# A change to a kernel

A Trainium2 kernel in raw Bass. Each change is traced through the code before it is run; then its result is given, and at the end why.

## The inputs

From the reference program:

~~~python
D_MODEL = 2048
BATCH = 1
SEQ = 256
DEPTH = 2
DEC_BATCH = 1
DEC_SEQ = 64
PAST_LEN = 128
CHUNK = 64
N_META = 16
ROPE_THETA = 10000.0
EPS = 1e-6
Q_BLOCK = 128
N_AB = (DEPTH + 1) // 2
N_CD = DEPTH // 2
A_HEADS = 8
A_KV_HEADS = 2
A_HEAD_DIM = D_MODEL // 2 // A_HEADS
IDX_HEADS = 16
IDX_DIM = 64
TOPK_MAX = 256
B_HEADS = 8
B_Q_RANK = D_MODEL // 4
B_KV_RANK = D_MODEL // 8
B_NOPE = 128
B_ROPE = 64
B_V = D_MODEL // 2 // B_HEADS
C_WIDTH = D_MODEL // 2
C_BLOCKS = 8
C_BLOCK = C_WIDTH // C_BLOCKS
CONV_W = 4
RG_C = 8.0
D_HEADS = 4
D_KDIM = D_MODEL // 2 // D_HEADS
D_VDIM = 256
D_FF = 4 * D_MODEL
AB_SPLITS = [A_HEADS * A_HEAD_DIM, A_KV_HEADS * A_HEAD_DIM, A_KV_HEADS * A_HEAD_DIM,
             IDX_HEADS * IDX_DIM, IDX_DIM, IDX_HEADS, B_Q_RANK, B_KV_RANK, B_ROPE]
AB_IN = sum(AB_SPLITS)
AB_OUT = A_HEADS * A_HEAD_DIM + B_HEADS * B_V
CD_SPLITS = [C_WIDTH, C_WIDTH, D_HEADS * D_KDIM, D_HEADS * D_KDIM, D_HEADS * D_VDIM, D_HEADS * D_VDIM]
~~~

The reference program's inputs, by name, type and shape:

~~~text
x_prompt: float32 [1, 256, 2048]
x_sample: float32 [1, 64, 2048]
cache_a_k: float32 [1, 1, 128, 2, 128]
cache_a_v: float32 [1, 1, 128, 2, 128]
cache_a_kidx: float32 [1, 1, 128, 64]
cache_b_latent: float32 [1, 1, 128, 256]
cache_b_krope: float32 [1, 1, 128, 64]
state_c_conv: float32 [1, 1, 3, 1024]
state_c_h: float32 [1, 1, 1024]
state_d_s: float32 [1, 1, 4, 256, 256]
meta_tokens: float32 [16, 2048]
norm_mix: float32 [2, 2048]
norm_mlp: float32 [2, 2048]
ab_w_in: float32 [1, 2048, 3472]
ab_w_out: float32 [1, 2048, 2048]
a_q_norm: float32 [1, 128]
a_k_norm: float32 [1, 128]
b_q_lat_norm: float32 [1, 512]
b_w_uq: float32 [1, 512, 1536]
b_kv_lat_norm: float32 [1, 256]
b_w_ukv: float32 [1, 256, 2048]
b_qn_norm: float32 [1, 128]
b_qr_norm: float32 [1, 64]
b_kn_norm: float32 [1, 128]
b_kr_norm: float32 [1, 64]
cd_w_in: float32 [1, 2048, 6144]
cd_w_out: float32 [1, 2048, 2048]
c_conv_w: float32 [1, 4, 1024]
c_conv_b: float32 [1, 1024]
c_gate_a_w: float32 [1, 8, 128, 128]
c_gate_a_b: float32 [1, 1024]
c_gate_x_w: float32 [1, 8, 128, 128]
c_gate_x_b: float32 [1, 1024]
c_lambda: float32 [1, 1024]
d_out_norm: float32 [1, 256]
mlp_w_up: float32 [2, 2048, 8192]
mlp_w_down: float32 [2, 8192, 2048]
~~~

## The kernel

This version passes the check below. Parts that the changes do not touch are left out, as marked.

~~~python
from contextlib import ExitStack
import numpy as np
import concourse.bass as bass
from concourse import mybir
F32 = mybir.dt.float32
F32R = mybir.dt.float32r
ACT = mybir.ActivationFunctionType
ALU = mybir.AluOpType
P = 128
D = 2048
KT = D // P
NS_TOK, NMETA, SEQ = 64, 16, 256
TP = NMETA + SEQ
T = NS_TOK + TP
PAST = 128
KEYS = PAST + T
CHUNK = 64
EPS = 1e-6
UNIT = 1024
CU = 8
NR = 4
U_ABIN, N_ABIN = 0, 7
U_UQ = U_ABIN + CU * N_ABIN
U_KN = U_UQ + 6
U_V = U_KN + 2
U_ABOUT = U_V + 2
U_MLP0 = U_ABOUT + 4 * CU
U_CDIN, N_CDIN = U_MLP0 + 32 * CU, 12
GATE_CHUNKS, GATE_AT = (2, 3, 4, 5), 6
U_CDOUT = U_CDIN + N_CDIN * CU + len(GATE_CHUNKS)
U_MLP1 = U_CDOUT + 4 * CU
N_UNITS = U_MLP1 + 32 * CU
G_ABIN = 0
G_ABOUT = G_ABIN + N_ABIN
G_MLP0 = G_ABOUT + 4
G_CDIN = G_MLP0 + 32
G_CDOUT = G_CDIN + N_CDIN
G_MLP1 = G_CDOUT + 4
G_END = G_MLP1 + 32
KA, KK, WI, QI, CKV, VA, CQ, QA = 0, 2, 3, 4, 12, 14, 16, 20
CX, CG, DK, DQ, DV, DG = 0, 8, 16, 24, 32, 40
def cd_chunk(c):
    return U_CDIN + CU * c + sum(g < c for g in GATE_CHUNKS), CU + (c in GATE_CHUNKS)
QT = [(0, 0, 208), (80, 128, 336), (208, 128, 464)]
SEG = [0, 208, 416, 752]
QN = [(0, 80), (80, 208), (208, 336)]
KTILE = [(0, 128), (128, 208), (208, 336), (336, 464)]
TT = [(0, 80), (80, 208), (208, 336)]
SAMPLE = slice(NMETA, NMETA + NS_TOK)
I0, O0 = (NMETA, 80, 208), (0, 320, 576)
NPT = 704
TOPK_S, TOPK_P = (PAST + NS_TOK) // 4, SEQ // 4
NEG, TAKEN = -1e30, -3e38
GAIN = {}
# ... lines 55 to 59 left out
    GAIN[_name] = _n
    _n += _w
NGAIN = _n
GAMMA = [1.0 - 2.0 ** (-5.0 - h) for h in range(4)]
def at(i, per, c):
    if i is None:
        return c
    return i * per + c
class Chain:
    def __init__(self, eng, sem):
        self.eng, self.sem, self.n = eng, sem, 0
    def mark(self, ins):
        ins.then_inc(self.sem, 1)
        self.n += 1
        return self.n
    def need(self, n):
        self.eng.wait_ge(self.sem, n)
    def link(self, ins):
        self.need(self.mark(ins))
def build(nc, x_in, wstream, gains_in, cst_in, tabs_in, adm_in, ret_in, decq_in,
# ... lines 80 to 82 left out
    with ctx:
        def sem(name):
            return ctx.enter_context(nc.semaphore(name))
        base, end = 16512, 229344
        cur = [base]
        def keep(name, shape, dt=F32):
            t = nc.alloc_sbuf_tensor_at(name, shape, dt, offset=cur[0])
            cur[0] += int(np.prod(shape[1:])) * 4
            cur[0] = (cur[0] + 31) // 32 * 32
            return t
        def place(name, shape, offset, dt=F32):
            size = int(np.prod(shape[1:])) * 4
            assert offset % 32 == 0 and offset + size <= end, (name, offset, size, end)
            return nc.alloc_sbuf_tensor_at(name, shape, dt, offset=offset)
        TB = T * 4
# ... lines 98 to 105 left out
        gains = keep("gains", [P, NGAIN])
# ... lines 107 to 117 left out
        A = cur[0]
# ... lines 119 to 127 left out
        sdq = place("sdq", [P, T], A + 14 * TB)
        sqq = place("sqq", [P, 12, T], A + 20 * TB)
        rbq = place("rbq", [P, 4, T], A + 24 * TB)
        sdk = place("sdk", [P, KEYS], A + 28 * TB)
        B = A + 2 * KT * TB
# ... lines 133 to 136 left out
        C = B + 28 * TB
# ... lines 138 to 142 left out
        W = C3 + 2 * KEYS * 4
# ... lines 144 to 153 left out
        V = W + 9 * 1024 + 4096 + 3072
# ... lines 155 to 192 left out
        PS = ctx.enter_context(nc.psum_tensor("PS", [P, 8, 512], F32))
        def gcol(name, i=0, rows=slice(0, P)):
            c = GAIN[name] + i
            return gains[rows, c:c + 1]
        stage_full = [sem(f"stage_full{i}") for i in range(NR)]
        hi_ready = sem("hi_ready")
# ... lines 199 to 210 left out
        dchain, pchain = sem("dchain"), sem("pchain")
        hh_ready, hl_ready, hsq_done = sem("hh_ready"), sem("hl_ready"), sem("hsq_done")
        latsq, latms, latsd, lat_ready, lath_ready, latl_ready = (
            sem("latsq"), sem("latms"), sem("latsd"), sem("lat_ready"), sem("lath_ready"),
            sem("latl_ready"))
        va_psum, tok_copied = sem("va_psum"), sem("tok_copied")
        k_sq, k_ms, k_psum, k_sd, k_rinv, k_turned = (sem("k_sq"), sem("k_ms"), sem("k_psum"), sem("k_sd"),
                                                      sem("k_rinv"), sem("k_turned"))
        qi_turned = sem("qi_turned")
        qa_sq, qa_ms, qa_sd, qa_rinv, qa_bc, qa_turned = (
            sem("qa_sq"), sem("qa_ms"), sem("qa_sd"), sem("qa_rinv"), sem("qa_bc"), sem("qa_turned"))
        qb_sq, qb_ms, qb_sd, qb_rinv, qb_bc, qb_turned = (
            sem("qb_sq"), sem("qb_ms"), sem("qb_sd"), sem("qb_rinv"), sem("qb_bc"), sem("qb_turned"))
        kn_raw, kn_sq, kn_ms, kn_sd, kn_rinv, kn_bc, kn_turned = (
            sem("kn_raw"), sem("kn_sq"), sem("kn_ms"), sem("kn_sd"), sem("kn_rinv"), sem("kn_bc"), sem("kn_turned"))
        kpad_ready, pair_ready = sem("kpad_ready"), sem("pair_ready")
        idx_psum, relu_ready, idx_added, bias_ready = (sem("idx_psum"), sem("relu_ready"),
                                                       sem("idx_added"), sem("bias_ready"))
        qkv_evac = sem("qkv_evac")
        sc_psum, smax, p_ready, pn_ready = sem("sc_psum"), sem("smax"), sem("p_ready"), sem("pn_ready")
        pt_psum, pta_ready, ptb_ready = sem("pt_psum"), sem("pta_ready"), sem("ptb_ready")
        o_psum, moh_ready, mol_ready = sem("o_psum"), sem("moh_ready"), sem("mol_ready")
        out_s = sem("out_s")
        tab2_in, cx_in, cx_copied, conv_outs = sem("tab2_in"), sem("cx_in"), sem("cx_copied"), sem("conv_outs")
        clast_ready, exp_ready, tanh_ready, asq_ready, w_ready = (
            sem("clast_ready"), sem("exp_ready"), sem("tanh_ready"), sem("asq_ready"), sem("w_ready"))
        cx_zero = sem("cx_zero")
        xc_ready, xch_ready, xcl_ready = sem("xc_ready"), sem("xch_ready"), sem("xcl_ready")
        gate_ready = sem("gate_ready")
        sqrt_ready, igx_ready, scan_done = sem("sqrt_ready"), sem("igx_ready"), sem("scan_done")
        gelu_in, gelu_sig = sem("gelu_in"), sem("gelu_sig")
# ... lines 242 to 257 left out
        def halves(k):
            cs = (ALL, LIVE)[k // 2]
            t0 = (DK, DQ)[k // 2] + 4 * (k % 2)
            v = z2[:, t0:t0 + 4, :].rearrange("p (h e) t -> p h e t", e=2)
            cosb, sinb = (tab[:, i, cs].unsqueeze(1).to_broadcast([P, 2, cs.stop - cs.start]) for i in range(2))
            return v[:, :, 0, cs], v[:, :, 1, cs], cosb, sinb, rr[:, :, :, cs]
        X_FINAL = [0, G_MLP0, G_CDIN, G_MLP1]
        NORM_G = [G_ABIN, G_MLP0, G_CDIN, G_MLP1]
        X_PIECES = [(t, t + 1) for t in range(4)] + [(t, t + 2) for t in range(4, KT, 2)]
        ALL, LIVE = slice(0, T), slice(NMETA, T)
        COLS = [ALL, ALL, ALL, LIVE]
        MOVES = ((slice(0, NS_TOK), SAMPLE), (slice(NS_TOK, NS_TOK + NMETA), slice(0, NMETA)),
                 (slice(NMETA + NS_TOK, T),) * 2)
        CD_COLS = [ALL, ALL, LIVE, LIVE, ALL, ALL, LIVE, LIVE, ALL, ALL, LIVE, LIVE]
        def SB(n):
            return 4 * (1 - NORM_G[n] % 2) + 3
        IDX_AT = [(3, 4), (3, 5), (3, 6)] + [(4, k) for k in range(1, 6)]
        @block.sync
        def _(sp):
            def x_piece(i):
                a, b = X_PIECES[i]
                sp.dma_start(x[:, a:b], x_in[:, a:b]).then_inc(x_in_s[i], 16)
# ... lines 280 to 304 left out
        def _(act):
            def split(u, i=None, per=0):
                s = u % NR
                act.wait_ge(stage_full[s], at(i, 16 * per // NR, 16 * (u // NR + 1)))
                if u >= NR:
                    act.wait_ge(unit_done, at(i, per, u - NR + 1))
                act.activation(w_hi[:, s, :], stage[:, s, :], ACT.Copy).then_inc(hi_ready, 1)
            def step(u0, i=None, per=0, last=False, hook=None, each=None):
                for k in range(NR, CU + (0 if last else NR)):
                    split(u0 + k, i, per)
                    if hook and k == NR + 5:
                        hook()
                    if each:
                        each(k)
            def norm_tiles(n, t0, t1):
                for t in range(t0, t1):
                    for src, dst in MOVES if n == 2 else ((COLS[n],) * 2,):
                        e = act.activation(xh[:, t, dst], x[:, t, src], ACT.Copy, scale=gcol("norm", 16 * n + t))
                    e.then_inc(xh_ready, 1)
            def norm_ahead(n):
                def f(k):
                    if k == NR:
                        act.wait_ge(evac, X_FINAL[n] - 1)
                    if k < NR + 6:
                        norm_tiles(n, 2 * (k - NR), 2 * (k - NR) + 2)
                return f
            def norm_rest(n):
                act.wait_ge(evac, X_FINAL[n])
                norm_tiles(n, 12, KT)
            def rms(n):
                def f():
                    act.wait_ge(ssum_done, n + 1)
                    act.activation(rstd[:, COLS[n]], PS[:, SB(n), COLS[n]], ACT.Sqrt, scale=1.0 / D,
                                   bias=gcol("eps")).then_inc(rms_ready, 1)
                return f
            def attend(g0, h0, sb):
                pb, ob = 4 - sb, 6 - sb
                for s in range(8 + 3):
                    if s < 8:
                        g = g0 + s
                        act.wait_ge(smax, g + 1)
                        for q in range(3):
                            seg = pr[:, g % 3, SEG[q]:SEG[q + 1]]
                            e = act.activation(seg, seg, ACT.Exp, bias=mx[:, g % 3, q:q + 1],
                                               accum_out=rsum[:, g % 3, q:q + 1])
                        e.then_inc(p_ready, 1)
                    if 2 <= s < 10:
                        g = g0 + s - 2
                        act.wait_ge(pt_psum, g + 1)
                        if g >= 2:
                            act.wait_ge(o_psum, g - 1)
                        act.activation(pta[:, g % 2], PS[:, pb, :].rearrange("p (a b) -> p a b", a=4),
                                       ACT.Copy).then_inc(pta_ready, 1)
                    if s >= 3:
                        g = g0 + s - 3
                        act.wait_ge(o_psum, g + 1)
                        act.activation(moh[:, h0 + s - 3, :], PS[:, ob + g % 2, 0:T],
                                       ACT.Copy).then_inc(moh_ready, 1)
            def mlp(n, u_mlp, g_mlp, L, whole, ahead=None):
                cs = COLS[n]
                def body(f):
                    for c in range(4):
                        step(u_mlp + CU * c, f, 64, hook=rms(n) if whole and c == 0 else None)
                        g = 16 * L + c
                        act.wait_ge(evac, at(f, 8, g_mlp + c + 1))
                        if not (whole and c == 0 and L == 0):
                            act.wait_ge(hl_ready, at(f, 4, g))
                        act.activation(mt2[:, :, cs], mt1[:, :, cs], ACT.Square).then_inc(hsq_done, 1)
                        act.wait_ge(hsq_done, at(f, 4, g + 1))
                        act.activation(hh[:, 4 * c:4 * c + 4, cs], mt2[:, :, cs], ACT.Copy).then_inc(hh_ready, 1)
                    for c in range(4):
                        step(u_mlp + 32 + CU * c, f, 64, each=ahead if c == 3 else None)
                return body
            def mlp_last(u_mlp, g_mlp, L):
# ... lines 379 to 388 left out
                for c in range(4):
                    step(u_mlp + 64 * f + 32 + CU * c, last=c == 3)
                    if c:
                        act.wait_ge(evac, G_END - 4 + c)
                        act.dma_start(y_out[:, 4 * c - 4:4 * c], x[:, 4 * c - 4:4 * c]).then_inc(y_outs, 16)
            act.dma_start(gains[:], gains_in).then_inc(gains_in_s, 16)
            def x_piece(i):
                act.wait_ge(x_in_s[i], 16)
                norm_tiles(0, *X_PIECES[i])
            def squares(g):
                act.activation(xsq[:, 4 * g:4 * g + 4, :], x[:, 4 * g:4 * g + 4, :], ACT.Square).then_inc(xsq_ready, 1)
# ... lines 400 to 411 left out
            def start_piece(j):
                if 4 <= j < 8:
                    x_piece(j + 2)
                    squares(j - 4)
            def softplus_input():
                lam = gains[:, GAIN["lam"]:GAIN["lam"] + 8]
                act.activation(spt[:, 0, :], lam, ACT.Abs).then_inc(sp_abs, 1)
                act.wait_ge(sp_abs, 1)
                act.activation(spt[:, 1, :], spt[:, 0, :], ACT.Exp, scale=-1.0).then_inc(sp_exp, 1)
            def ab_piece(g, j):
# ... lines 422 to 425 left out
                if g == 1:
# ... lines 427 to 429 left out
                    if j == 7:
                        act.wait_ge(k_ms, 1)
                        act.activation(sdr[0:8], PS[0:8, 0, 0:T], ACT.Sqrt, bias=gcol("eps", rows=slice(0, 8))
                                       ).then_inc(k_sd, 1)
                    if j == 10:
                        act.wait_ge(k_psum, 1)
                        act.activation(wiT[:].rearrange("p a b -> p (a b)"), PS[:, 0, 0:48],
                                       ACT.Copy).then_inc(tok_copied, 1)
                for n, (gc, k) in enumerate(IDX_AT):
                    if (g, j) == (gc, k + 4):
                        for h in (2 * n, 2 * n + 1):
# ... lines 441 to 451 left out
                if g == 4 and j == 10:
                    act.wait_ge(latms, 1)
                    act.activation(sdm[:, 0, :], PS[:, 7, 0:T], ACT.Sqrt, scale=1.0 / 256,
                                   bias=gcol("eps")).then_inc(latsd, 1)
                    act.wait_ge(va_psum, 1)
                    act.activation(vA[:, 2:4, :], PS[:, 5, :].rearrange("p (a b) -> p a b", a=2), ACT.Copy)
# ... lines 458 to 461 left out
                if g == 5 and j == 7:
                    act.wait_ge(latms, 2)
                    act.activation(sdm[:, 1, :], PS[:, 0, 0:T], ACT.Sqrt, scale=1.0 / 512,
                                   bias=gcol("eps")).then_inc(latsd, 1)
                if (g, j) in ((6, 4), (7, 3)):
                    if g == 6:
# ... lines 468 to 476 left out
                if (g, j) in ((6, 6), (7, 5)):
                    act.wait_ge(qa_ms, g - 5)
                    act.activation(sdr[0:8], PS[0:8, 4 * (1 - g % 2), 0:T], ACT.Sqrt,
                                   bias=gcol("eps", rows=slice(0, 8))).then_inc(qa_sd, 1)
            for g in range(N_ABIN):
                for j in range(NR, CU + NR):
                    split(U_ABIN + CU * g + j)
                    if g == 0:
                        start_piece(j)
                    if g == 0 and j == NR + 7:
                        act.wait_ge(ssum_done, 1)
                        act.activation(rstd[:].rearrange("p (a b) -> p a b", a=2), PS[:, 0:2, T:T + T // 2], ACT.Sqrt,
                                       scale=1.0 / D, bias=gcol("eps")).then_inc(rms_ready, 1)
                    ab_piece(g, j)
            ab_piece(7, 3)
            for k in range(6):
                split(U_UQ + 4 + k)
                ab_piece(7, 4 + k)
                if k % 2:
                    c = k // 2
                    act.wait_ge(qkv_evac, c + 1)
                    act.activation(sqq[:, 4 * c:4 * c + 4], qb[:, 4 * c:4 * c + 4, :], ACT.Square).then_inc(qb_sq, 1)
            act.wait_ge(qb_ms, 1)
            act.activation(sdq[0:16], PS[0:16, 4, 0:T], ACT.Sqrt, bias=gcol("eps", rows=slice(0, 16))
                           ).then_inc(qb_sd, 1)
            attend(0, 0, 0)
            softplus_input()
            for c in range(2):
                act.wait_ge(unit_done, U_KN + c + 1)
                if c == 0:
                    act.wait_ge(out_s, 64)
                k4 = kn[:, 4 * c:4 * c + 4, :]
                act.activation(k4, PS[:, 0:4, 0:KEYS], ACT.Copy).then_inc(kn_raw, 1)
                act.wait_ge(kn_raw, c + 1)
                act.activation(sqk[:, c], k4, ACT.Square).then_inc(kn_sq, 1)
                split(U_KN + 4 + c)
            for c in range(2):
                act.wait_ge(unit_done, U_V + c + 1)
                dst = vB[:, :, 512 * c:512 * c + 512]
                act.activation(dst[0:80, 1, :], PS[0:80, 1, :], ACT.Copy)
                act.activation(dst[:, 0, :], PS[:, 0, :], ACT.Copy)
                act.activation(dst[:, 2:4, :], PS[:, 2:4, :], ACT.Copy).then_inc(qkv_evac, 1)
                split(U_V + 4 + c)
                if c == 0:
                    act.wait_ge(kn_ms, 1)
                    act.activation(sdk[0:8], PS[0:8, 4, 0:KEYS], ACT.Sqrt, bias=gcol("eps", rows=slice(0, 8))
                                   ).then_inc(kn_sd, 1)
            attend(8, 8, 4)
# ... lines 525 to 532 left out
            def gate_piece(c, j):
                g = c - 2
                if 0 <= g < 4:
# ... lines 536 to 551 left out
                    if j == 10:
# ... lines 553 to 556 left out
                        for n in range(4):
                            dst, bias = (rg, "ga_b") if n < 2 else (ig, "gx_b")
                            act.activation(dst[:, n % 2, :], PS[:, 4 * (1 - (G_CDIN + c) % 2) + n, 0:T],
                                           ACT.Sigmoid, bias=gcol(bias, 2 * g + n % 2)).then_inc(gate_ready, 1)
                g = c - 3
                if 0 <= g < 4:
# ... lines 563 to 575 left out
                    if j == 8:
                        act.wait_ge(w_ready, g + 1)
                        act.activation(tv[:], tv[:], ACT.Sqrt).then_inc(sqrt_ready, 1)
                if c == 6 and j == 10:
                    act.wait_ge(gelu_in, 1)
# ... lines 581 to 613 left out
            for h in range(4):
# ... lines 615 to 624 left out
                act.activation(osd[:, LIVE], PS[:, 0, LIVE], ACT.Sqrt, scale=1.0 / 256,
                               bias=gcol("eps")).then_inc(osd_ready, 1)
                if h == 0:
                    act.activation(sgd[:, 4:8, LIVE], z2[:, DG + 4:DG + 8, LIVE], ACT.Sigmoid).then_inc(silu_sig, 1)
# ... lines 629 to 642 left out
        def _(dve):
            ch = Chain(dve, dchain)
            def split(u, i=None, per=0):
                s = u % NR
                dve.wait_ge(hi_ready, at(i, per, u + 1))
                dve.tensor_tensor(w_lo[:, s, :], stage[:, s, :], w_hi[:, s, :].bitcast(F32),
                                  ALU.subtract).then_inc(lo_ready, 1)
            def step(u0, take, i=None, per=0, last=False, each=None):
                for k in range(NR, CU + (0 if last else NR)):
                    if k == CU + NR - 1:
                        take()
                    split(u0 + k, i, per)
                    if each:
                        each(k)
                if last:
                    take()
            def norm_tiles(n, t0, t1):
                for t in range(t0, t1):
                    dve.wait_ge(xh_ready, 16 * n + t + 1)
                    for src, dst in MOVES if n == 2 else ((COLS[n],) * 2,):
                        e = dve.scalar_tensor_tensor(xl[:, t, dst], x[:, t, src], gcol("norm", 16 * n + t),
                                                     xh[:, t, dst].bitcast(F32), ALU.mult, ALU.subtract)
                    e.then_inc(xl_ready, 1)
            def norm_ahead(n):
                def f(k):
                    if k < NR + 6:
                        norm_tiles(n, 2 * (k - NR), 2 * (k - NR) + 2)
                return f
            def norm_rest(n):
                dve.wait_ge(evac, X_FINAL[n])
                norm_tiles(n, 12, KT)
            def rms(n):
                dve.wait_ge(rms_ready, n + 1)
                ch.link(dve.reciprocal(rstd[:, COLS[n]], rstd[:, COLS[n]]))
            rstd4 = rstd[:].unsqueeze(1).to_broadcast([P, 4, T])
            def banks(g, cs=ALL):
                b = 4 * (g % 2)
                return PS[:, b:b + 4, cs]
            def take_scaled(u0, g, dst, i=None, su=0, sg=0):
                dve.wait_ge(unit_done, at(i, su, u0 + CU))
                dve.tensor_tensor(dst, banks(g), rstd4, ALU.mult).then_inc(evac, 1)
            def take_added(u0, g, c, cs, i=None, su=0):
                dve.wait_ge(unit_done, at(i, su, u0 + CU))
                dst = x[:, 4 * c:4 * c + 4, cs]
                dve.tensor_tensor(dst, banks(g, cs), dst, ALU.add).then_inc(evac, 1)
            z24 = z2[:].rearrange("p (c m) t -> p c m t", m=4)
            def attend(g0, h0, bias, scale, sb):
                pb, ob = 4 - sb, 6 - sb
                for s in range(8 + 3):
                    if g0 == 0 and s == 10:
                        dve.wait_ge(qb_sd, 1)
                        dve.reciprocal(sdq[0:16], sdq[0:16]).then_inc(qb_rinv, 1)
                    if s < 8:
                        g = g0 + s
                        dve.wait_ge(sc_psum, g + 1)
                        if g >= 3:
                            dve.wait_ge(pt_psum, g - 2)
                        for q in range(3):
                            src = PS[:, sb + 2 * (g % 2) + q // 2, SEG[q] - 416 * (q // 2):SEG[q + 1] - 416 * (q // 2)]
                            e = dve.tensor_tensor_reduce(pr[:, g % 3, SEG[q]:SEG[q + 1]], src,
                                                         bias[:, SEG[q]:SEG[q + 1]], scale, TAKEN,
                                                         ALU.add, ALU.max, mx[:, g % 3, q:q + 1])
                        ch.link(e)
                        dve.tensor_scalar(mx[:, g % 3, :], mx[:, g % 3, :], -1.0, None,
                                          ALU.mult).then_inc(smax, 1)
                    if 1 <= s < 9:
                        g = g0 + s - 1
                        dve.wait_ge(p_ready, g + 1)
                        ch.link(dve.reciprocal(rsum[:, g % 3, :], rsum[:, g % 3, :]))
                        for q in range(3):
                            seg = pr[:, g % 3, SEG[q]:SEG[q + 1]]
                            e = dve.tensor_scalar(seg, seg, rsum[:, g % 3, q:q + 1], None, ALU.mult)
                        e.then_inc(pn_ready, 1)
                    if 2 <= s < 10:
                        g = g0 + s - 2
                        dve.wait_ge(pt_psum, g + 1)
                        if g >= 2:
                            dve.wait_ge(o_psum, g - 1)
                        dve.tensor_copy(ptb[0:80, g % 2], PS[0:80, pb + 1, 0:384].rearrange(
                            "p (a b) -> p a b", a=3)).then_inc(ptb_ready, 1)
                    if s >= 3:
                        g = g0 + s - 3
                        dve.wait_ge(moh_ready, g + 1)
                        dve.tensor_tensor(mol[:, h0 + s - 3, :], PS[:, ob + g % 2, 0:T],
                                          moh[:, h0 + s - 3, :].bitcast(F32),
                                          ALU.subtract).then_inc(mol_ready, 1)
            def take_up(u0, g, c, f, whole, L, cs):
                dve.wait_ge(unit_done, at(f, 64, u0 + CU))
                if not (whole and c == 0 and L == 0):
                    dve.wait_ge(hh_ready, at(f, 4, 16 * L + c))
                dve.scalar_tensor_tensor(mt1[:, :, cs], banks(g, cs), 0.0,
                                         rstd[:, cs].unsqueeze(1).to_broadcast([P, 4, cs.stop - cs.start]),
                                         ALU.max, ALU.mult).then_inc(evac, 1)
            def low_h(c, f, L, cs):
                dve.wait_ge(hh_ready, at(f, 4, 16 * L + c + 1))
                dve.tensor_tensor(hl[:, 4 * c:4 * c + 4, cs], mt2[:, :, cs], hh[:, 4 * c:4 * c + 4, cs].bitcast(F32),
                                  ALU.subtract).then_inc(hl_ready, 1)
            def mlp(n, u_mlp, g_mlp, L, whole, last=False, ahead=None):
                cs = COLS[n]
                def body(f):
                    for c in range(4):
                        def take():
                            if whole and c == 0:
                                rms(n)
                            take_up(u_mlp + CU * c, g_mlp + c, c, f, whole, L, cs)
                        step(u_mlp + CU * c, take, f, 64)
                        low_h(c, f, L, cs)
                    for c in range(4):
                        step(u_mlp + 32 + CU * c,
                             lambda: take_added(u_mlp + 32 + CU * c, g_mlp + c, c, cs, f, 64), f, 64,
                             last=last and c == 3, each=ahead if c == 3 else None)
                return body
# ... lines 755 to 769 left out
            def start_sum(j):
                if 6 <= j < 9:
                    dve.wait_ge(xsq_ready, j - 4)
                    n = 4 * (j - 5)
                    ch.link(dve.tensor_tensor(xsq[:, 0:4], xsq[:, 0:4], xsq[:, n:n + 4], ALU.add))
                if j == 8:
                    ch.link(dve.tensor_tensor(xsq[:, 0:2], xsq[:, 0:2], xsq[:, 2:4], ALU.add))
                    dve.tensor_tensor(ssq[:, 0], xsq[:, 0], xsq[:, 1], ALU.add).then_inc(ssq_ready, 1)
            def softplus():
# ... lines 779 to 788 left out
                ch.link(dve.tensor_tensor(u_, u_, z_, ALU.mult))
                lam = gains[:, GAIN["lam"]:GAIN["lam"] + 8]
                ch.link(dve.tensor_scalar(z_, lam, -1.0, 0.0, ALU.mult, ALU.max))
                ch.link(dve.scalar_tensor_tensor(u_, u_, 2.0, z_, ALU.mult, ALU.add))
                dve.tensor_scalar(sp8[:, 0, :], u_, 8.0, None, ALU.mult).then_inc(sp_ready, 1)
                dve.tensor_scalar(sp8[:, 1, :], u_, -8.0, None, ALU.mult).then_inc(sp_ready, 1)
            def tabb(k, n):
                return tab[:, k, :].unsqueeze(1).to_broadcast([P, n, T])
            def half_sines(out, q, k, side, gain=None):
                a, b = (slice(0, 64), slice(64, P)) if side == 0 else (slice(64, P), slice(0, 64))
                n = q.shape[1]
                tb = tab[a, k + 1, :].unsqueeze(1).to_broadcast([64, n, T])
                if gain is None:
                    return ch.mark(dve.tensor_tensor(out[b], q[a], tb, ALU.mult))
                return ch.mark(dve.scalar_tensor_tensor(out[b], q[a], gcol(gain, rows=a), tb, ALU.mult, ALU.mult))
            def ab_piece(g, j):
                side = PS[:, 4 * (1 - g % 2):4 * (1 - g % 2) + 4, 0:T]
# ... lines 806 to 919 left out
                def take():
                    if g == 0:
                        rms(0)
                    take_scaled(U_ABIN + CU * g, g, zt4[:, g])
                step(U_ABIN + CU * g, take, each=lambda j: ab_piece(g, j))
            ab_piece(7, 3)
            for k in range(6):
                if k % 2:
                    c = k // 2
                    dve.wait_ge(unit_done, U_UQ + 2 * c + 2)
                    dve.tensor_copy(qb[:, 4 * c:4 * c + 4, :], PS[:, 4:8, 0:T]).then_inc(qkv_evac, 1)
                split(U_UQ + 4 + k)
                ab_piece(7, 4 + k)
# ... lines 933 to 971 left out
            def state_queries(h):
                if h >= 2:
                    dve.wait_ge(do_psum, h - 1)
                q8 = z2[:, DQ + 2 * h:DQ + 2 * h + 2, SAMPLE]
                dve.tensor_tensor(qd[:, h % 2], q8, decq[:, h, :].unsqueeze(1).to_broadcast([P, 2, NS_TOK]),
                                  ALU.mult).then_inc(qd_ready, 1)
# ... lines 978 to 1058 left out
            def decayed_scores(h):
                dve.wait_ge(ds_psum, h + 1)
                dve.wait_ge(mask_in[h % 2], 16 * (h // 2 + 1))
                dve.tensor_tensor(pT[0:80, h % 2, 0:320], PS[0:80, 3, 0:320], dmask[0:80, h % 2, 0:320],
                                  ALU.mult)
                dve.tensor_tensor(pT[:, h % 2, 320:NPT], PS[:, 4, 0:384], dmask[:, h % 2, 320:NPT],
                                  ALU.mult).then_inc(pT_ready, 1)
            dve.wait_ge(s0_in_s, 16)
            decayed_scores(0)
            for h in range(4):
# ... lines 1069 to 1080 left out
                for e_ in range(2):
                    dve.scalar_tensor_tensor(osq[:, e_, LIVE], PS[:, 1 + e_, LIVE], gcol("dn", e_), osd[:, LIVE],
                                             ALU.mult, ALU.mult).then_inc(on_ready, 1)
                dve.wait_ge(on_ready, 2 * h + 2)
# ... lines 1085 to 1102 left out
        def _(pe):
            def product(u, j, kt, rh, rl, first, last, bank0, m=4, cols=ALL):
                s = u % NR
                for o in range(m):
                    c = 512 * j + P * o
                    wh, wl = w_hi[:, s, c:c + P], w_lo[:, s, c:c + P]
                    out = PS[:, bank0 + o, cols]
                    pe.matmul(out, wh, rh, start=first, stop=False)
                    pe.matmul(out, wh, rl, start=False, stop=False)
                    mm = pe.matmul(out, wl, rh, start=False, stop=last)
                return mm
# ... lines 1114 to 1127 left out
            def need_x(n):
                return lambda k: pe.wait_ge(xl_ready, 16 * n + 2 * k + 2)
            def sum_squares(n):
                def f(k=5):
                    if k != 5:
                        return
                    pe.wait_ge(ssq_ready, n + 1)
                    pe.wait_ge(evac, NORM_G[n])
                    pe.matmul(PS[:, SB(n), COLS[n]], ones, ssq[:, 2 if n == 2 else 0, COLS[n]], start=True,
                              stop=True).then_inc(ssum_done, 1)
                return f
            def attend(g0, scores, values, sb, tail):
                pb, ob = 4 - sb, 6 - sb
                for s in range(8 + 3):
                    if s < 8:
                        g = g0 + s
                        if s >= 2:
                            pe.wait_ge(smax, g - 1)
                        for q, (t0, k0, k1) in enumerate(QT):
                            o = SEG[q] - 416 * (q // 2)
                            mm = scores(s, PS[:, sb + 2 * (g % 2) + q // 2, o:o + k1 - k0], t0, k0, k1)
                        mm.then_inc(sc_psum, 1)
                    if 2 <= s < 10:
                        g = g0 + s - 2
                        pe.wait_ge(pn_ready, g + 1)
                        if g == 0:
                            pe.wait_ge(qb_sd, 1)
                        if g == 8:
                            pe.wait_ge(kn_turned, 2)
                        if s >= 3:
                            pe.wait_ge(pta_ready, g)
                            pe.wait_ge(ptb_ready, g)
                        for a, (q, k) in enumerate(((0, 0), (1, 2), (2, 2), (2, 3))):
                            o = SEG[q] + KTILE[k][0] - QT[q][1]
                            pe.transpose(PS[:, pb, P * a:P * a + P], pr[:, g % 3, o:o + P], ident)
                        for q in range(3):
                            o = SEG[q] + KTILE[1][0] - QT[q][1]
                            mm = pe.transpose(PS[0:80, pb + 1, P * q:P * q + P], pr[:, g % 3, o:o + 80], ident)
                        mm.then_inc(pt_psum, 1)
                    if s >= 3:
                        g = g0 + s - 3
                        h = s - 3
                        pe.wait_ge(pta_ready, g + 1)
                        pe.wait_ge(ptb_ready, g + 1)
                        if s >= 5:
                            pe.wait_ge(mol_ready, g - 1)
                        for q, (t0, t1_) in enumerate(QN):
                            out = PS[:, ob + g % 2, t0:t1_]
                            n = t1_ - t0
                            full = {0: [(0, 0)], 1: [(1, 2)], 2: [(2, 2), (3, 3)]}[q]
                            pe.matmul(out, values(h, 1)[0:80], ptb[0:80, g % 2, q, 0:n], start=True,
                                      stop=False)
                            for a, (slot, k) in enumerate(full):
                                mm = pe.matmul(out, values(h, k), pta[:, g % 2, slot, 0:n], start=False,
                                               stop=a == len(full) - 1)
                        mm.then_inc(o_psum, 1)
                    if s >= 8:
                        tail(s)
            def sel(kind, j, n=8):
                c = GAIN[kind] + 15 - j
                return gains[:, c:c + n]
            def spread(out, j, rows, n=8):
                return pe.matmul(out, ident[0:n, j:j + 1].to_broadcast([n, P]), rows, start=True, stop=True)
            def ab_side(g):
                def hook(k):
                    bank = 4 * (1 - g % 2)
                    if (g, k) == (1, 2):
                        pe.wait_ge(evac, 1)
                        pe.wait_ge(k_sq, 1)
                        for j, kind in enumerate(("sel128", "sel128", "sel64")):
                            mm = pe.matmul(PS[0:8, 0, 0:T], sel(kind, j), sq4[:, j, :], start=j == 0,
                                           stop=j == 2)
                        mm.then_inc(k_ms, 1)
                    if (g, k) == (1, 5):
                        pe.wait_ge(k_rinv, 1)
                        for j in range(3):
                            spread(PS[:, 1 + j, 0:T], j, sdr[0:8])
                        for q, (t0, _, _) in enumerate(QT):
                            mm = pe.transpose(PS[:, 0, 16 * q:16 * q + 16], zt[0:16, WI, t0:t0 + P],
                                              ident[0:16, 0:16])
                        mm.then_inc(k_psum, 1)
                    if (g, k) in IDX_AT:
# ... lines 1210 to 1217 left out
                        for h in (2 * n, 2 * n + 1):
                            b = bank + 2 * (h % 2)
                            for q, (t0, k0, k1) in enumerate(QT):
                                o = SEG[q] - 416 * (q // 2)
                                mm = pe.matmul(PS[:, b + q // 2, o:o + k1 - k0], zt[:, QI + h // 2, t0:t0 + P],
# ... lines 1223 to 1243 left out
                    if (g, k) in ((6, 2), (7, 1)):
                        pe.wait_ge(evac, g)
                        pe.wait_ge(qa_sq, g - 5)
                        for j in range(4):
                            mm = pe.matmul(PS[0:8, bank, 0:T], sel("sel128", j), sq4[:, j, :], start=j == 0,
                                           stop=j == 3)
                        mm.then_inc(qa_ms, 1)
# ... lines 1251 to 1288 left out
                else:
                    chunk(U_ABIN + CU * g, g, xh, xl, hook=ab_side(g))
            pe.wait_ge(latl_ready, 1)
            pe.wait_ge(qa_turned, 1)
            for c in range(3):
                if c:
                    pe.wait_ge(qkv_evac, c)
                for k in range(2):
                    u = U_UQ + 2 * c + k
                    pe.wait_ge(lo_ready, u + 1)
                    for j in range(2):
                        kt = 2 * k + j
                        mm = product(u, j, kt, qlath[:, kt, :], qlatl[:, kt, :], kt == 0, kt == 3, 4)
                    mm.then_inc(unit_done, 1)
                    ab_side(7)(2 * c + k)
            pe.wait_ge(qkv_evac, 3)
            pe.wait_ge(qb_sq, 2)
            for j in range(8):
                pe.matmul(PS[0:16, 4, 0:T], sel("sel128", j, 16), sqq[:, j, :], start=j == 0, stop=False)
            pe.wait_ge(qb_sq, 3)
            for j in range(4):
                c = GAIN["selpair"] + 14 - (8 + 2 * j)
                mm = pe.matmul(PS[0:16, 4, 0:T], gains[:, c:c + 16], sqq[:, 8 + j, :], start=False, stop=j == 3)
            mm.then_inc(qb_ms, 1)
            pe.wait_ge(qa_turned, 2)
            def scores_a(h, out, t0, k0, k1):
                return pe.matmul(out, zt[:, QA + h, t0:t0 + P], kA[:, h // 4, k0:k1], start=True, stop=True)
            def keys_b(c):
                u = U_KN + c
                pe.wait_ge(lo_ready, u + 1)
                if c:
                    pe.wait_ge(kn_raw, c)
                else:
                    pe.wait_ge(latl_ready, 2)
                    pe.wait_ge(smax, 8)
                for j in range(2):
                    mm = product(u, j, j, lath[:, j, :], latl[:, j, :], j == 0, j == 1, 0, cols=slice(0, KEYS))
                mm.then_inc(unit_done, 1)
            attend(0, scores_a, lambda h, k: vA[:, k, P * (h // 4):P * (h // 4) + P], 0,
                   lambda s: keys_b(0) if s == 9 else None)
            def spread_qb(c):
# ... lines 1330 to 1335 left out
                for j in range(4):
                    if c < 2:
                        mm = spread(PS[:, 4 + j, 0:T], 4 * c + j, sdq[0:16], 16)
                    else:
                        mm = pe.matmul(PS[:, 4 + j, 0:T], pairrow[0:16, j], sdq[0:16], start=True, stop=True)
                mm.then_inc(qb_bc, 1)
            def values_b(c):
                u = U_V + c
                s = u % NR
                pe.wait_ge(lo_ready, u + 1)
                for k, (a, b) in enumerate(KTILE):
                    out = PS[0:b - a, k, :]
                    for j in range(2):
                        wh, wl = w_hi[:, s, 512 * j:512 * j + 512], w_lo[:, s, 512 * j:512 * j + 512]
                        pe.matmul(out, lath[:, j, a:b], wh, start=j == 0, stop=False)
                        pe.matmul(out, latl[:, j, a:b], wh, start=False, stop=False)
                        mm = pe.matmul(out, lath[:, j, a:b], wl, start=False, stop=j == 1)
                mm.then_inc(unit_done, 1)
# ... lines 1354 to 1361 left out
            for j in range(8):
                mm = pe.matmul(PS[0:8, 4, 0:KEYS], sel("sel128", j), sqk[:, j // 4, j % 4, :], start=j == 0,
                               stop=j == 7)
            mm.then_inc(kn_ms, 1)
            pe.wait_ge(qkv_evac, 4)
            values_b(1)
            pe.wait_ge(kn_rinv, 1)
            for c in range(2):
                if c:
                    pe.wait_ge(qkv_evac, 5)
                for j in range(4):
                    mm = spread(PS[:, 4 * (1 - c) + j, 0:KEYS], 4 * c + j, sdk[0:8])
                mm.then_inc(kn_bc, 1)
            pe.wait_ge(qb_turned, 4)
            def need_heads(k):
                if k == 0:
                    pe.wait_ge(smax, 16)
                    pe.wait_ge(mol_ready, 8)
                if k >= 4:
                    pe.wait_ge(mol_ready, 2 * k + 2)
            def scores_b(h, out, t0, k0, k1):
                pe.wait_ge(kn_turned, 1 + h // 4)
                pe.matmul(out, qb[:, h, t0:t0 + P], kn[:, h, k0:k1], start=True, stop=False)
                return pe.matmul(out, qb[:, 8 + h // 2, t0:t0 + P], kpad[:, 2 + h % 2, k0:k1], start=False,
                                 stop=True)
# ... lines 1387 to 1391 left out
            def mlp(n, u_mlp, g_mlp, L, whole):
                def body(f):
                    for c in range(4):
                        if whole and c == 1:
                            pe.wait_ge(rms_ready, n + 1)
                        chunk(u_mlp + CU * c, g_mlp + c, xh, xl, f, 64, 8,
                              need=need_x(n) if whole and c == 0 else None,
                              hook=sum_squares(n) if whole and c == 0 else None, cs=COLS[n])
                    for c in range(4):
                        chunk(u_mlp + 32 + CU * c, g_mlp + 4 + c, hh, hl, f, 64, 8, cs=COLS[n],
                              need=(lambda k: pe.wait_ge(hl_ready, at(f, 4, 16 * L + k // 2 + 1)))
                              if c == 0 else None)
                return body
# ... lines 1405 to 1458 left out
            def decayed_scores(h, parts=(1, 2, 0)):
                if h:
                    pe.wait_ge(pT_ready, h)
                for j in parts:
                    bank, o, i0 = ((3, 0, I0[0]), (4, 0, I0[1]), (4, 256, I0[2]))[j]
                    a, b = TT[j]
                    for d in range(2):
                        mm = pe.matmul(PS[0:b - a, bank, o:o + T - i0], z2[:, DK + 2 * h + d, a:b],
                                       z2[:, DQ + 2 * h + d, i0:T], start=d == 0, stop=d == 1)
                if 0 in parts:
                    mm.then_inc(ds_psum, 1)
            def prompt_state(h):
                pe.wait_ge(ktok_ready, h + 1)
                for d in range(2):
                    out = PS[:, 5, 256 * d:256 * d + 256]
                    pe.matmul(out, ktok[0:80, h % 2, 0, P * d:P * d + P], vtok[0:80, h % 2, 0, :],
                              start=True, stop=False)
                    for k in (1, 2):
                        mm = pe.matmul(out, ktok[:, h % 2, k, P * d:P * d + P], vtok[:, h % 2, k, :],
                                       start=False, stop=k == 2)
                mm.then_inc(st_psum, 1)
            def sample_state(h):
                if h:
                    pe.wait_ge(osd_ready, h)
                for d in range(2):
                    mm = pe.matmul(PS[:, 0, 256 * d:256 * d + 256], ksam[0:80, P * d:P * d + P],
                                   vtok[0:80, h % 2, 0, :], start=True, stop=True)
                mm.then_inc(st_psum, 1)
# ... lines 1487 to 1506 left out
            def output_squares(h):
                pe.wait_ge(osq_ready, h + 1)
                pe.wait_ge(st_sample, h + 1)
                for e in range(2):
                    mm = pe.matmul(PS[:, 0, LIVE], ones, osq[:, e, LIVE], start=e == 0, stop=e == 1)
                mm.then_inc(oms_psum, 1)
# ... lines 1513 to 1558 left out
            def send(dst, src):
                pool.dma_start(dst, src).then_inc(out_s, 16)
                outs[0] += 16
# ... lines 1562 to 1602 left out
            def gate_input(g):
                pool.wait_ge(gate_ready, 4 * g + 4)
                pool.tensor_tensor(ig[:], ig[:], xc[:], ALU.mult).then_inc(igx_ready, 1)
# ... lines 1606 to 1661 left out
def send_state(pool, h, so, s_out, st_sample, st_prompt, st_out):
    pool.wait_ge(st_sample, h + 1)
    pool.dma_start(s_out[:, 0, h], so[:, h % 2]).then_inc(st_out[h % 2], 16)
    pool.wait_ge(st_prompt, h + 1)
    pool.dma_start(s_out[:, 1, h], so[:, 2 + h % 2]).then_inc(st_out[h % 2], 16)
def constants():
    pos = np.concatenate([PAST + np.arange(NS_TOK), np.arange(TP)]).astype(np.float32)
    order = np.r_[NS_TOK:NS_TOK + NMETA, 0:NS_TOK, NS_TOK + NMETA:T]
    def angles(dim):
        inv = (np.float32(10000.0) ** (-np.arange(0, dim, 2, dtype=np.float32) / np.float32(dim))).astype(np.float32)
        return (inv[:, None] * pos[None, :]).astype(np.float32).astype(np.float64)
    tabs = np.zeros((P, 6, T), np.float32)
    a = np.tile(angles(128), (2, 1))
    tabs[:, 0], tabs[:, 1] = np.cos(a), np.sin(a)
    a = np.tile(angles(64), (4, 1))
# ... lines 1677 to 1715 left out
def kernel(**inputs):
# ... lines 1717 to 1722 left out
    def cols(v):
        return v.reshape(-1, P).T
    def pair_rows(v):
        return np_.concatenate([v[:32], v[:32], v[32:], v[32:]])[:, None]
# ... lines 1727 to 1746 left out
    def units(m):
        k, n = m.shape
        return m.reshape(k // 256, 2, P, n // 512, 512).transpose(3, 0, 2, 1, 4).reshape(-1, P, UNIT)
    w = a["cd_w_in"][0]
    cd_w = np_.concatenate([w[:, 0:2048], w[:, 3072:4096], w[:, 2048:3072], w[:, 4096:]], 1)
    def mlp_units(i):
        up, down = a["mlp_w_up"][i], a["mlp_w_down"][i]
        return [x_ for f in range(4) for x_ in (units(up[:, D * f:D * f + D]), units(down[D * f:D * f + D]))]
# ... lines 1755 to 1773 left out
    sel = np_.zeros((P, 2, 31), f4)
# ... lines 1775 to 1778 left out
    gains = np_.concatenate(
        [cols(n) for n in norms]
        + [a["a_q_norm"][0][:, None], a["a_k_norm"][0][:, None], kkg, pair_rows(a["b_qr_norm"][0]),
           a["b_qn_norm"][0][:, None], a["b_kn_norm"][0][:, None], cols(a["b_q_lat_norm"][0]),
           cols(a["b_kv_lat_norm"][0])]
        + [cols(a["c_conv_w"][0][j]) for j in range(4)]
# ... lines 1785 to 1800 left out
    for name, v in ins:
        v = np_.ascontiguousarray(v)
        arrays[f"in_{name}"] = v
        args.append(nc.dram_tensor(f"in_{name}", v.shape, mybir.dt.from_np(v.dtype), kind="ExternalInput").ap())
    for name, shape in outs:
        args.append(nc.dram_tensor(f"out_{name}", shape, F32, kind="ExternalOutput").ap())
    build(nc, *args)
    r = _run(nc, [arrays], core_ids=[0])
    o = {name: np_.asarray(r.results[0][f"out_{name}"]) for name, _ in outs}
    def rows(v):
        return v.transpose(2, 1, 0).reshape(v.shape[2], -1)
    y, k, v, lat = rows(o["y"]), rows(o["k"]), rows(o["v"]), rows(o["lat"])
# ... lines 1813 to 1825 left out
~~~

## The check

Each version is built for the chip and then run in the instruction-level simulator with its race detector on. The run must end, and the outputs must be finite and agree with the reference within bounds. A version can fail by a data race, a semaphore race, a deadlock, NaN or inf, wrong values, a read of memory that it has not written, or a refusal by the build. The simulator fills memory that was never written with NaN and refuses most reads of bytes that still belong to an earlier tile.

## Change 1, to the kernel above

~~~diff
--- before.py
+++ after.py
@@ -223,6 +223,7 @@
             sem("qb_sq"), sem("qb_ms"), sem("qb_sd"), sem("qb_rinv"), sem("qb_bc"), sem("qb_turned"))
         kn_raw, kn_sq, kn_ms, kn_sd, kn_rinv, kn_bc, kn_turned = (
             sem("kn_raw"), sem("kn_sq"), sem("kn_ms"), sem("kn_sd"), sem("kn_rinv"), sem("kn_bc"), sem("kn_turned"))
+        qb_taken = sem("qb_taken")
         kpad_ready, pair_ready = sem("kpad_ready"), sem("pair_ready")
         idx_psum, relu_ready, idx_added, bias_ready = (sem("idx_psum"), sem("relu_ready"),
                                                        sem("idx_added"), sem("bias_ready"))
@@ -360,6 +361,11 @@
                         act.wait_ge(o_psum, g + 1)
                         act.activation(moh[:, h0 + s - 3, :], PS[:, ob + g % 2, 0:T],
                                        ACT.Copy).then_inc(moh_ready, 1)
+                    if g0 == 0 and s == 8:
+                        softplus_input()
+                        act.wait_ge(qb_taken, 1)
+                        act.activation(sdq[0:16], sdq[0:16], ACT.Sqrt, bias=gcol("eps", rows=slice(0, 16))
+                                       ).then_inc(qb_sd, 1)
             def mlp(n, u_mlp, g_mlp, L, whole, ahead=None):
                 cs = COLS[n]
                 def body(f):
@@ -496,11 +502,7 @@
                     c = k // 2
                     act.wait_ge(qkv_evac, c + 1)
                     act.activation(sqq[:, 4 * c:4 * c + 4], qb[:, 4 * c:4 * c + 4, :], ACT.Square).then_inc(qb_sq, 1)
-            act.wait_ge(qb_ms, 1)
-            act.activation(sdq[0:16], PS[0:16, 4, 0:T], ACT.Sqrt, bias=gcol("eps", rows=slice(0, 16))
-                           ).then_inc(qb_sd, 1)
             attend(0, 0, 0)
-            softplus_input()
             for c in range(2):
                 act.wait_ge(unit_done, U_KN + c + 1)
                 if c == 0:
@@ -713,6 +715,9 @@
                             seg = pr[:, g % 3, SEG[q]:SEG[q + 1]]
                             e = dve.tensor_scalar(seg, seg, rsum[:, g % 3, q:q + 1], None, ALU.mult)
                         e.then_inc(pn_ready, 1)
+                    if g0 == 0 and s == 1:
+                        dve.wait_ge(qb_ms, 1)
+                        dve.tensor_copy(sdq[0:16], PS[0:16, 4, 0:T]).then_inc(qb_taken, 1)
                     if 2 <= s < 10:
                         g = g0 + s - 2
                         dve.wait_ge(pt_psum, g + 1)
@@ -1147,11 +1152,13 @@
                             o = SEG[q] - 416 * (q // 2)
                             mm = scores(s, PS[:, sb + 2 * (g % 2) + q // 2, o:o + k1 - k0], t0, k0, k1)
                         mm.then_inc(sc_psum, 1)
+                    if g0 == 0 and s == 1:
+                        query_sums()
                     if 2 <= s < 10:
                         g = g0 + s - 2
                         pe.wait_ge(pn_ready, g + 1)
                         if g == 0:
-                            pe.wait_ge(qb_sd, 1)
+                            pe.wait_ge(qb_taken, 1)
                         if g == 8:
                             pe.wait_ge(kn_turned, 2)
                         if s >= 3:
@@ -1301,15 +1308,16 @@
                         mm = product(u, j, kt, qlath[:, kt, :], qlatl[:, kt, :], kt == 0, kt == 3, 4)
                     mm.then_inc(unit_done, 1)
                     ab_side(7)(2 * c + k)
-            pe.wait_ge(qkv_evac, 3)
-            pe.wait_ge(qb_sq, 2)
-            for j in range(8):
-                pe.matmul(PS[0:16, 4, 0:T], sel("sel128", j, 16), sqq[:, j, :], start=j == 0, stop=False)
-            pe.wait_ge(qb_sq, 3)
-            for j in range(4):
-                c = GAIN["selpair"] + 14 - (8 + 2 * j)
-                mm = pe.matmul(PS[0:16, 4, 0:T], gains[:, c:c + 16], sqq[:, 8 + j, :], start=False, stop=j == 3)
-            mm.then_inc(qb_ms, 1)
+            def query_sums():
+                pe.wait_ge(qkv_evac, 3)
+                pe.wait_ge(qb_sq, 2)
+                for j in range(8):
+                    pe.matmul(PS[0:16, 4, 0:T], sel("sel128", j, 16), sqq[:, j, :], start=j == 0, stop=False)
+                pe.wait_ge(qb_sq, 3)
+                for j in range(4):
+                    c = GAIN["selpair"] + 14 - (8 + 2 * j)
+                    mm = pe.matmul(PS[0:16, 4, 0:T], gains[:, c:c + 16], sqq[:, 8 + j, :], start=False, stop=j == 3)
+                mm.then_inc(qb_ms, 1)
             pe.wait_ge(qa_turned, 2)
             def scores_a(h, out, t0, k0, k1):
                 return pe.matmul(out, zt[:, QA + h, t0:t0 + P], kA[:, h // 4, k0:k1], start=True, stop=True)
~~~

### Trace

**Step 1. The diff, in order.**
- New semaphore `qb_taken`.
- ACT `attend`, at `g0 == 0 and s == 8`: `softplus_input()`, a wait for `qb_taken` 1, an in-place Sqrt on `sdq[0:16]`, `qb_sd` +1.
- ACT: the wait on `qb_ms` and the Sqrt from PSUM bank 4 before `attend(0, 0, 0)` go, as does `softplus_input()` after it.
- DVE `attend`, at `s == 1`: wait `qb_ms` 1, copy `PS[0:16, 4, 0:T]` (336 columns) to `sdq[0:16]`, `qb_taken` +1.
- PE `attend`, at `s == 1`: `query_sums()`. The `g == 0` gate waits on `qb_taken` instead of `qb_sd`.
- PE: the 12 matmuls into bank 4, with waits `qkv_evac` 3 and `qb_sq` 2 and 3, become `query_sums`.

**Step 2. Names and legality.** `query_sums` and `softplus_input` are each defined in the engine's function before `attend(0, ...)` is called, so both closures resolve. The call from `attend(8, ...)` is excluded by `g0 == 0`. VectorE may read PSUM and write SBUF. The copy is F32 on 16 partitions from partition 0. The Sqrt has SBUF in and out, with its bias on rows 0 to 15. One more semaphore is needed; the total cannot be formed because some `sem` lines are left out, and the growth is one.

**Step 3. PSUM banks in the first attention.** With `sb = 0`, `pb, ob = 4 - sb, 6 - sb` gives transposes in banks 4 and 5, outputs in 6 and 7, and scores in 0 to 3. Could scores for s=0 and s=1 now run too early, with `qkv_evac` 3 no longer ahead of them?
- The three UQ chunks go to banks 4 to 7 (`product(..., 4)`), and `qkv_evac` is counted on `dve.tensor_copy(qb[...], PS[:, 4:8, 0:T])`. Scores touch none of those banks.
- Banks 0 to 3 belong to the side work of group 7 (`4 * (1 - 7 % 2)` = 0). `pe.wait_ge(qa_turned, 2)` remains before `attend`. The increment of `qa_turned` is in left-out lines, so its exact place cannot be read. The printed Sqrt at (7,5), which reads bank 0, feeds `qa_sd`, earlier in that same chain.
- `scores_a` reads `zt` QA rows and `kA`, neither of which is made by the UQ copies or by `sqq`.

The first write to bank 4 is in `query_sums`, after `qkv_evac` 3. Banks 5, 6 and 7 are next written at s=2 and s=3, later on PE's queue; the Trainium skill's page on TensorE states that matmuls start and complete in program order. The removed wait therefore still stands before every write to banks 4 to 7.

**Step 4. Bank 4 handover.** `query_sums` puts `start=True` on its first matmul only and `stop=True` on the last, with no other matmul into bank 4 between them. `qb_ms` becomes 1 on the last matmul. DVE waits for 1, copies, and the copy itself raises `qb_taken`. The first transposes to bank 4, at s=2 with g=0, wait for `pn_ready` 1 and `qb_taken` 1. ACT reads bank 4 only after `pt_psum` 1. So PE, DVE, PE, ACT take turns, which meets the skill's PSUM rule that two engines must be kept apart by bank and quadrant.

**Step 5. Do the waits close a cycle?** First trips:
- PE s=0: scores, `sc_psum` 1. PE s=1: scores, `sc_psum` 2, then `query_sums`. Its needs, `qkv_evac` 3 and `qb_sq` 3, come from DVE and ACT before their `attend` calls.
- DVE s=0: `smax` 1. DVE s=1: `sc_psum` 2, `smax` 2, `p_ready` 1 (ACT s=0), `pn_ready` 1, `qb_ms` 1, `qb_taken` 1.
- PE s=2: `smax` 1, scores, `pn_ready` 1, `qb_taken` 1. All are met.

Middle: ACT s=5 waits `pt_psum` 4 and `o_psum` 3, as before. ACT s=8 does g=6 `pta` and g=5 `moh`, then the softplus pair, then `qb_taken` 1, long met. The added Sqrt needs nothing from DVE s=9 or 10.

Last: DVE s=9 needs `moh_ready` 7 from ACT s=9, after the Sqrt. DVE s=10 waits `qb_sd` 1 first, already raised at ACT s=8, then `moh_ready` 8. PE s=9 reaches `keys_b(0)` with `smax` 8, raised at DVE s=7. No cycle appears. Left-out DVE lines before `attend` cannot be checked for waits.

**Step 6. `sdq` order.** DVE copies the raw mean squares; ACT waits on `qb_taken` and takes Sqrt with eps in place; DVE waits on `qb_sd` and takes the reciprocal, raising `qb_rinv`. Each pair is joined by an instruction-attached increment. The arithmetic is the same: sqrt(sum + eps), then reciprocal. Rows 16 and up are not read, as `spread` and the pair matmul take `sdq[0:16]`. The bytes at `A + 14 * TB` were already reserved from before attention until after the reciprocal, so a later write needs no new space.

**Step 7. `sqq` lives longer.** `sqq` covers A+20·TB to A+32·TB and must now survive until s=1. `rbq` at A+24·TB overlaps `sqq[4:8]`, and `sdk` at A+28·TB overlaps from `sqq[8]`. `sdk` is written by ACT after the first attention, behind `kn_ms`. The writer of `rbq` is in left-out lines; its name ties it to the spread that follows `qb_rinv`, at DVE s=10. Newly concurrent writes are `pr` for g=0 and 1, `mx` and `rsum`. Their placements are left out, so a clash with `sqq` cannot be excluded, and none is shown.

**Step 8. `softplus_input` earlier.** It reads `gains` and writes `spt`, and runs once. `sp_abs` and `sp_exp` reach the same values, only sooner. ACT's Abs to Exp dependency keeps `act.wait_ge(sp_abs, 1)`. Where `spt` lies is not printed.

**Step 9. Other waits on `qb_sd`.** Printed waiters were PE at g=0, now replaced, and DVE s=10. The replacement guards the same hazard, since the reader of bank 4 is now DVE.

**Step 10. Forecast.** No fault follows from the printed lines. The riskiest new access is the DVE copy from bank 4 just before PE transposes into it; `pe.wait_ge(qb_taken, 1)` closes it. The remaining doubt is the unseen placement of `pr`, `mx`, `rsum` and `spt` against the longer life of `sqq`, which would appear as a data race. A pass is expected.

Verdict before the run: it passes the check (chance of passing: 82 in 100).

### Result

The version passed the check. It also gave the right result on a Trainium2 chip.

## Why change 1 passed

A near version failed with a data race:

~~~text
PsumBankConflict: PSUM bank conflict (core 0): Activation READ(PS) and the earlier PE WRITE(PS) both use PSUM bank 6, partitions 0-31, and nothing orders them: the earlier instruction is PE instruction #1737 and engine Activation is only synchronized with PE instructions through #1723.
Prior Instruction I-7819 :  PE Matmult out=[dt.float32@PS_set+3280:[[4096, 128], [1, 128]]] in=[dt.float32@pta_95_set+384:[[1024, 128], [1, 128]], dt.float32@vA_99_set+896:[[1024, 128], [1, 128]]] start_tensor_calc=False stop_tensor_calc=True tile_size=(128, 128) tile_position=(0, 0)  update:S[o_psum]++1
[cut]
~~~

From that version to this one (the hunks that bear on the fault; one other is left out):

~~~diff
--- before.py
+++ after.py
@@ -363,7 +364,7 @@
                     if g0 == 0 and s == 8:
                         softplus_input()
-                        act.wait_ge(qb_ms, 1)
-                        act.activation(sdq[0:16].rearrange("p (a b) -> p a b", a=2), PS[0:16, 6:8, T:T + T // 2],
-                                       ACT.Sqrt, bias=gcol("eps", rows=slice(0, 16))).then_inc(qb_sd, 1)
+                        act.wait_ge(qb_taken, 1)
+                        act.activation(sdq[0:16], sdq[0:16], ACT.Sqrt, bias=gcol("eps", rows=slice(0, 16))
+                                       ).then_inc(qb_sd, 1)
             def mlp(n, u_mlp, g_mlp, L, whole, ahead=None):
                 cs = COLS[n]
@@ -715,4 +716,7 @@
                             e = dve.tensor_scalar(seg, seg, rsum[:, g % 3, q:q + 1], None, ALU.mult)
                         e.then_inc(pn_ready, 1)
+                    if g0 == 0 and s == 1:
+                        dve.wait_ge(qb_ms, 1)
+                        dve.tensor_copy(sdq[0:16], PS[0:16, 4, 0:T]).then_inc(qb_taken, 1)
                     if 2 <= s < 10:
                         g = g0 + s - 2
@@ -1154,4 +1158,6 @@
                         g = g0 + s - 2
                         pe.wait_ge(pn_ready, g + 1)
+                        if g == 0:
+                            pe.wait_ge(qb_taken, 1)
                         if g == 8:
                             pe.wait_ge(kn_turned, 2)
@@ -1303,18 +1309,13 @@
                     mm.then_inc(unit_done, 1)
                     ab_side(7)(2 * c + k)
-            half_t = [slice(0, T // 2), slice(T // 2, T)]
             def query_sums():
                 pe.wait_ge(qkv_evac, 3)
                 pe.wait_ge(qb_sq, 2)
                 for j in range(8):
-                    for i, cs in enumerate(half_t):
-                        pe.matmul(PS[0:16, 6 + i, T:T + T // 2], sel("sel128", j, 16), sqq[:, j, cs], start=j == 0,
-                                  stop=False)
+                    pe.matmul(PS[0:16, 4, 0:T], sel("sel128", j, 16), sqq[:, j, :], start=j == 0, stop=False)
                 pe.wait_ge(qb_sq, 3)
                 for j in range(4):
                     c = GAIN["selpair"] + 14 - (8 + 2 * j)
-                    for i, cs in enumerate(half_t):
-                        mm = pe.matmul(PS[0:16, 6 + i, T:T + T // 2], gains[:, c:c + 16], sqq[:, 8 + j, cs], start=False,
-                                       stop=j == 3)
+                    mm = pe.matmul(PS[0:16, 4, 0:T], gains[:, c:c + 16], sqq[:, 8 + j, :], start=False, stop=j == 3)
                 mm.then_inc(qb_ms, 1)
             pe.wait_ge(qa_turned, 2)
~~~

The easiest place to break is the PSUM home of the query sums, since `attend` reuses its banks. Here they go to bank 4 at s=1. DVE copies them out after `dve.wait_ge(qb_ms, 1)`, and PE's first transposes into bank 4 stand behind `pe.wait_ge(qb_taken, 1)`. ACT's Sqrt at s=8 then touches only SBUF.

The near version kept the sums in spare columns of banks 6 and 7, and ACT read `PS[0:16, 6:8, T:T + T // 2]` at s=8. ACT had then waited for `o_psum` 6 (g=5). PE at s=9 needs `pta_ready` 7, which ACT raises earlier in its s=8, and `pn_ready` 8, `ptb_ready` 7 and `mol_ready` 5 from DVE, none of which waits for that read, so it may write g=6 into bank 6 during it.

The message fits. Offset 3280 is bank 6, column 208. `vA` +896 is k=3 with h of 4 or more, so likely h=6. From #1723 to #1737 is 14 instructions: 7 transposes and 7 matmuls.

The rule is the PSUM page's: guard by bank and quadrant, not by address. Disjoint columns did not help.

The trace in hindsight. The forecast was right. Step 4 decided it: PE, DVE, PE and ACT take turns on bank 4 through `qb_ms`, `qb_taken` and `pt_psum`. Step 5 rightly found that the Sqrt at s=8 needs nothing from DVE's s=9 or 10.

Step 3 is false in one number: "Banks 5, 6 and 7 are next written at s=2 and s=3". Bank 5 is written at s=2 and bank 6 at s=3, but bank 7, `ob + g % 2` with g=1, first at s=4. Its conclusion stands.

Steps 3, 5, 7 and 8 leaned on left-out lines: the place of `qa_turned`, DVE waits before `attend`, the writer of `rbq` (guessed from its name), and the places of `pr`, `mx`, `rsum` and `spt`. For this run the pass settles the doubt about `sqq` living longer, as far as the checker sees; the chip run gave right values.

To carry over. When a PSUM result is moved into a pipelined loop, list every later writer of its whole bank and every read of that bank by another engine, not only those of its columns, and check that a wait that covers the reading instruction stands before each engine's next such access.
